# A change to a kernel

A Trainium2 kernel in raw Bass. Each change is traced through the code before it is run; then its result is given, and at the end why.

## The inputs

From the reference program:

~~~python
D_MODEL = 1024
BATCH = 1
SEQ = 512
DEPTH = 2
HEAD_DIM = 64
N_Q_HEADS = 8
N_KV_HEADS = 2
ATTN_WIDTH = N_Q_HEADS * HEAD_DIM
KV_WIDTH = N_KV_HEADS * HEAD_DIM
LRU_HEADS = 4
LRU_WIDTH = LRU_HEADS * HEAD_DIM
CONV_GROUPS = 4
CONV_WIDTH = CONV_GROUPS * HEAD_DIM
MIX_WIDTH = ATTN_WIDTH + LRU_WIDTH + CONV_WIDTH
IN_SPLITS = (ATTN_WIDTH, KV_WIDTH, KV_WIDTH, LRU_WIDTH, LRU_WIDTH, CONV_WIDTH, CONV_WIDTH, CONV_WIDTH)
IN_PROJ_WIDTH = sum(IN_SPLITS)
WINDOW = 128
BLOCK = 128
LRU_CONV_K = 4
SHORT_CONV_K = 3
LRU_C = 8.0
D_FF = ((8 * D_MODEL // 3 + 127) // 128) * 128
N_SUBLAYERS = 3
N_MOD = 3 * N_SUBLAYERS
EPS = 1e-6
NEG_INF = -1e30
GRID_W = 64
CTX_LEN = 256
N_MIXERS = 4
QBLOCK = 128
ROPE_BASE = 10000.0
LN_EPS = 1e-5
RMS_EPS = 1e-6
NEG_INF_2 = -1e30
DEEPNORM_ALPHA = (2.0 * DEPTH) ** 0.25
DEEPNORM_BETA = (8.0 * DEPTH) ** -0.25
MLA_HEADS = 16
MLA_NOPE_DIM = 64
MLA_ROPE_DIM = 32
MLA_V_DIM = 64
MLA_Q_LORA = 384
MLA_KV_LORA = 256
NA_HEADS = 16
NA_ROWS = 8
def setup_inputs(seed=0):
    out = dict(first_inputs(seed))
    for name, value in second_inputs(seed + 1).items():
        if name != "x":
            out[name + "_2"] = value
    return out
def setup_inputs(seed=0):
    import zlib
    import numpy as np
    out = dict(_drawn_inputs(seed))
    spreads = {}
    factors = {'attn_sinks': 2.971,
     'lru_gate_a_b': 8.0,
     'lru_gate_x_b': 8.0,
     'g_final': 2.831,
     'ctx_2': 5.454,
     'ada_b_2': 8.0,
     'ffn_conv_b_2': 37.583,
     'mla_q_norm_2': 8.0,
     'mla_kv_norm_2': 8.0,
     'mla_w_qb_2': 4.497,
     'na_rpb_2': 64.0}
    for name, (base, spread) in spreads.items():
        noise = np.random.default_rng([zlib.crc32(name.encode()), seed]).standard_normal(out[name].shape)
        drawn = base * np.exp(spread * noise) if base else spread * noise
        out[name] = jnp.asarray(drawn.astype(out[name].dtype))
    for name, factor in factors.items():
        out[name] = (out[name] * factor).astype(out[name].dtype)
    return out
~~~

## The kernel

This version passes the check below. Parts that the changes do not touch are left out, as marked.

~~~python
import numpy as np
import concourse.bass as bass
from concourse import mybir
F32 = mybir.dt.float32
F32R = mybir.dt.float32r
ACT = mybir.ActivationFunctionType
ALU = mybir.AluOpType
AX_X = mybir.AxisListType.X
ds = bass.ds
P = 128
D = 1024
S = 512
C = 256
# ... lines 14 to 17 left out
HALVES = ((0, 12), (12, FC - 12))
# ... lines 19 to 25 left out
NQ, HD = 8, 64
EPS_RMS, EPS_LN = 1e-6, 1e-5
ALPHA = (2.0 * DEPTH) ** 0.25
NEG = -1e30
# ... lines 30 to 32 left out
Q32 = 32
SUM_SLOTS = 12
T = C + S
NH = 16
PER = 4
LQ, LKV, NOPE, ROPE = 384, 256, 64, 32
DQ = NOPE + ROPE
GRID, NA_ROWS, NA_COLS, QC, KC_ = 64, 8, 16, 16, 32
ROWS = S // GRID
# ... lines 42 to 45 left out
        self.at = {}
# ... lines 47 to 51 left out
class Chain:
    def __init__(self, eng, sem):
        self.eng, self.sem, self.n = eng, sem, 0
    def step(self, ins):
        ins.then_inc(self.sem, 1)
        self.n = self.n + 1
        return self.n
    def wait(self, value):
        self.eng.wait_ge(self.sem, value)
    def link(self, ins):
        self.wait(self.step(ins))
    def loop(self, count, per, body, unroll=0):
# ... lines 64 to 103 left out
def gu_step(w, half, norm_first, gemv=None, lanes=1, conv=None, N=S, ctx=False):
    k0, n = HALVES[half]
    wp = weight_panels(w)
    return dict(kind="gu", iters=n // 2, shapes=[(KD, 2 * P)] * 2, n=n, wait_h=norm_first, gemv=gemv, lanes=lanes, conv=conv, k0=k0, N=N, ctx=ctx,
                dma=lambda i, j: [(None, wp[:, :, ds((j if conv is None else 1 - j) * FF + k0 * P + (i * 2 if j else i) * (P if j else 2 * P), 2 * P)])],
                totals=dict(g_read=n // 2, product=n // 2, hid_hi=n // 2, hid_lo=n // 2,
# ... lines 110 to 112 left out
SUMS = {None: {}, "ln": {}, "square": dict(squared=KD, square_summed=1), "mean": dict(mean_summed=1)}
# ... lines 114 to 117 left out
    return dict(squared=KD - n, pre_summed=1)
def ctx_in_of(i, j):
    return ((0,), (1, 2), (3,), (4, 5), (6,), (7,), (), ())[2 * i + j]
def dn_step(w, half, gate, gemv=None, lanes=1, N=S, ctx=False, sums=None, turns_rows=False, ctx_in=None):
    k0, nk = HALVES[half]
    wp = weight_panels(w)
    return dict(kind="dn", iters=KD // 2, shapes=[(nk, P)] * 2, nk=nk, gate=gate, gemv=gemv, lanes=lanes, N=N, ctx=ctx, sums=sums, turns_rows=turns_rows, ctx_in=ctx_in,
                dma=lambda i, j: [(None, wp[:, k0:k0 + nk, ds(j * P + i * (2 * P), P)])],
                totals=dict(down0=KD // 2, down1=KD // 2, **(squares_before_tail(1) if sums == "square" else SUMS[sums]),
                            **(dict(hc_tr=KD // 2, hc_in=KD // 2) if turns_rows else {}), **(dict(h_full=KD, h_hi=KD, h_ready=KD) if ctx_in else {})))
def proj_step(dma, gate, ctx_gate=None, sums=None, order=tuple(range(KD))):
    return dict(kind="proj", iters=2, shapes=[(KD, 2 * P)] * 2, gate=gate, ctx_gate=ctx_gate, sums=sums, order=order, N=S, ctx=False,
                dma=dma, totals=dict(proj0=2, proj1=2, **(squares_before_tail(2) if sums == "square" else SUMS[sums])))
# ... lines 131 to 168 left out
def mla_in_step(a):
    wp = weight_panels(a["mla_w_in_2"][0])
    spans = [(0, 256), (256, 512), (512, 640)]
    def dma(i, j):
        if j < 3:
            return [(None, wp[:, :, spans[j][0]:spans[j][1]])]
        return [(("cols", q * ROPE, ROPE), wp[:, :, LQ + LKV:LQ + LKV + ROPE]) for q in range(PER)]
    return dict(kind="mla_in", iters=1, shapes=[(KD, hi - lo) for lo, hi in spans] + [(KD, P)],
                dma=dma,
                totals=dict(low_out=4, low_sq=5, low_sum=2, low_dev=2, low_made=2, low_spread=2, low_full=5, low_hi=5, low_lo=5,
                            pe_rot=1, pe_key=1, rope_in=48))
def mla_step(a):
    wq, wkv = weight_panels(a["mla_w_qb_2"][0]), weight_panels(a["mla_w_kvb_2"][0])
    n = NH // PER
    pairs, units = PER // 2 * 6, PER * 6
    def dma(i, j):
        w, per, first, second = ((wq, DQ, NOPE, ROPE), (wkv, P, NOPE, HD))[j]
# ... lines 186 to 195 stand in the diff
NA_PANELS = [("qk", 0), ("v", 0)] + [p for i in range(3) for p in (("qk", 2 * i + 1), ("v", i + 1), ("qk", 2 * i + 2))] + [("qk", 7)]
NA_N, NA_ALL = 8, 8 * (NH // PER)
NA_FIRST = 6
BIAS_AHEAD = 3
CTX_SLOTS = [n % 4 for n in range(18)] + [(n + 2) % 4 for n in range(18, 38)]
def na_step(a):
    w = weight_panels(a["na_w_qkv_2"][0])
    def dma(i, j):
# ... lines 204 to 206 left out
        return [(("cols", c * P, P), w[:, :, c * D + n * P:c * D + (n + 1) * P]) for c in range(2)]
    n = NH // PER
    return dict(kind="na", iters=1, shapes=[(KD, 2 * P)] * len(NA_PANELS), dma=dma,
                totals=dict(fill_made=na_made(32), fill_out=33, bias_in0=PER // 2 * n * 16 * ROWS, bias_in1=PER // 2 * n * 16 * ROWS,
# ... lines 211 to 243 left out
def norm_step(mode, A, B=None, N=S, ctx=False, dst="h", then=None, fused=False):
    tot = {}
    if mode != "mod_h":
        tot.update(deviation=1)
    if mode == "ln_x":
        tot.update(centred=KD)
# ... lines 250 to 253 left out
    if mode in ("rms_x", "ln_x"):
        tot.update(x_new=KD)
    if mode in ("rms_h", "mod_h") or then:
        tot.update(h_full=KD, h_hi=KD, h_ready=KD)
    return dict(kind="norm", mode=mode, A=A, B=B, N=N, ctx=ctx, dst=dst, then=then, fused=fused, totals=tot)
def rms_step(then, tail, mods, g=None):
# ... lines 260 to 262 left out
        tot.update(half_used=1, half_added=1, squared=2 * n, square_summed=2)
    if g is not None:
        tot.update(x_new=KD)
    return dict(kind="rms", then=then, tail=tail, mods=mods, g=g, totals=tot)
# ... lines 267 to 270 left out
        tot.update(half_used=2)
    return dict(kind="ln", tail=tail, A=A, B=B, then=then, totals=tot)
def end_step(tail, g, b):
    return dict(kind="end", tail=tail, affine=(g, b),
                totals=dict(half_used=1, half_added=1, row_tr=8, row_copied=8, mean_made=2, row_squared=4, deviation=2, o_out=4, affine_in=32))
def mods_step(need, lo, hi, plus=(), half=()):
    return dict(kind="mods", need=need, spans=[(lo, hi, lo)] if isinstance(lo, int) else lo, plus=plus, half=half, totals={})
# ... lines 278 to 285 left out
        before = steps[-1] if l else None
# ... lines 287 to 310 left out
def mixer_step(a, l):
# ... lines 312 to 323 left out
    return dict(kind="mixer", iters=1, shapes=[(KD, 2 * P)] * 8, dma=dma, l=l, w=a["w_in"][l],
                totals=dict(in_evac=13, mix_fill=5, lconv=2, gates_mm=2, gates_r=2, gates_i=2, lru_t=1, lru_m=1, lru_q=1, lru_a=1, lru_s=1, v_turned=1, v_in=1,
# ... lines 326 to 336 left out
def build(nc, a, out):
    rows = vector_rows(a)
    col, at = {}, 0
# ... lines 340 to 385 left out
    for before, st in zip(streams, streams[1:]):
# ... lines 387 to 389 left out
    for before, st in zip(PLAN, PLAN[1:]):
        st["pre"] = before if before["kind"] in ("rms", "ln") else None
    totals = Counts()
# ... lines 393 to 397 left out
    place = [0]
    def sb(name, shape, dt=F32, at=None):
        size = 4 * int(np.prod(shape[1:]))
        off = place[0] if at is None else at
        if at is None:
            place[0] += -(-size // 32) * 32
        assert base + off + size <= nc.sbuf_usable_end, (name, base + off + size, nc.sbuf_usable_end)
        return nc.alloc_sbuf_tensor_at(name, shape, dt, offset=base + off)
# ... lines 406 to 408 left out
    h_at = place[0]
# ... lines 410 to 417 left out
    hid = place[0]
    hid_hi = sb("hid_hi", [P, 12 * S], F32R)
    hid_lo = sb("hid_lo", [P, 12 * S], F32R)
    tmp = place[0]
    gate_t = sb("gate_t", [P, 2, S])
    prod_t = sb("prod_t", [P, 2, S])
    squares = sb("squares", [P, 8, S], at=tmp)
    unit_t = sb("unit_t", [P, 2, S])
    full_t = sb("full_t", [P, 2, S])
    rstd = sb("rstd", [P, S])
    modc = sb("modc", [P, MOD_COLS])
    colv = sb("colv", [P, row_tiles * P])
# ... lines 430 to 436 stand in the diff
    row_in = sb("row_in", [P, row_tiles, P], at=hid)
    x_rows = sb("x_rows", [P, 4, D], at=hid + 4096)
    g_first = [g_raw[:, n, :, :] for n in range(2)]
    g_first += [sb(f"g_first_{n}", [P, KD, GP], at=hid + 20480 + 8192 * n)[:, :, :] for n in range(3)]
    g_first += [sb(f"g_first_{n + 5}", [P, KD, GP], at=at)[:, :, :] for n, at in enumerate((tmp, tmp + 8192, hc_at))]
    squares_c = sb("squares_c", [P, 8, C], at=hid + 32768)
    squares_h = sb("squares_h", [P, 8, S], at=h_at + 4 * KD * S)
    raw_more = [sb(f"raw_more{n}", [P, 2048], at=hid + 12288 + 24576 * n) for n in range(2)]
    row_squares = sb("row_squares", [P, D], at=h_at + 4 * KD * S)
    c_in = sb("c_in", [3 * KD, P], at=h_at + 4 * KD * S + 4 * D)
    c_rows = sb("c_rows", [P, 2, D], at=tmp + 8192)
    x_turned = sb("x_turned", [P, 4, D], at=h_at)
    affine = sb("affine", [P, 2, D], at=h_at + 16384)
    x_out = sb("x_out", [P, 4, D], at=g_raw_at)
    mq = sb("mq", [P, 4, S], at=hid)
    mk = sb("mk", [P, S], at=hid + 8192)
# ... lines 453 to 476 left out
    ch_hi = sb("ch_hi", [P, KD * C], F32R, at=hid)
    ch_lo = sb("ch_lo", [P, KD * C], F32R, at=hid + 8192)
# ... lines 479 to 482 left out
    low = sb("low", [P, 5, T], at=hid)
    low_pe = sb("low_pe", [P, T], at=tmp)
    low_squares = (sb("low_squares_q", [P, 3, T], at=spare), sb("low_squares_kv", [P, 2, T], at=hid + 16384 + 15360 + 9216))
    qn = sb("qn", [P, 2, S], at=h_at)
    qr = (sb("qr_even", [P, S], at=h_at + 4096), sb("qr_odd", [P, S], at=g_raw_at + 14336))
    qt = (sb("qt_even", [P, S], at=h_at + 6144), sb("qt_odd", [P, S], at=g_raw_at + 16384))
# ... lines 489 to 495 stand in the diff
    half_t = lambda n, g, h, t: prob_t[n % 2][:, g, 0:t * P].rearrange("p (t h q) -> p h t q", h=2, q=HD)[:, h, :, :]
    prob = (sb("prob_even", [P, 2, T], at=spare + 6144), sb("prob_odd", [P, 2, T], at=g_raw_at + 8192))
    o_lat = sb("o_lat", [P, KD, S], at=hid)
    o_ctx = sb("o_ctx", [P, KD, C], at=tmp)
    lat_hi = sb("lat_hi", [P, KD * S], F32R, at=hid + 16384)
    lat_lo = sb("lat_lo", [P, KD * S], F32R, at=hid + 32768)
    oc_hi = sb("oc_hi", [P, KD * C], F32R, at=hid)
    oc_lo = sb("oc_lo", [P, KD * C], F32R, at=hid + 8192)
    turns = sb("turns", [P, 2, S], at=tmp + 8192)
    turned = sb("turned", [P, S], at=tmp + 12288)
# ... lines 506 to 509 left out
    nq = sb("nq", [P, 2, S], at=g_raw_at)
    nk = sb("nk", [P, 2, T], at=g_raw_at + 4096)
# ... lines 512 to 523 left out
    ps_all = nc.alloc_psum_tensor("ps_all", [P, 8, S], F32)
    ps_g, ps_u, ps_d = ps_all[:, 0:2, :], ps_all[:, 2:4, :], ps_all[:, 4:6, :]
# ... lines 526 to 533 left out
    ps_mod, ps_s = ps_all[:, 6, :], ps_all[:, 7, :]
# ... lines 535 to 543 left out
    sem = {n: nc.alloc_semaphore(n) for n in names}
# ... lines 545 to 562 left out
    def half(k, h):
        return slice(k * S + h * HT, k * S + (h + 1) * HT)
# ... lines 565 to 571 left out
    def w_view(t, slot, shape):
        nk, n = shape
        return t[:, slot, 0:nk * n].rearrange("p (k n) -> p k n", n=n)
    def ahead(st, i, j, last):
        per = len(st["shapes"])
# ... lines 577 to 587 left out
    def part_view(t, st, j, part):
        nk = st["shapes"][j][0] // 2
# ... lines 590 to 595 left out
        slot, (nk, n) = raw_slot(st, i, j), st["shapes"][j]
        t = raw[:, slot, :] if slot < 2 else raw_more[slot - 2]
        return t[:, 0:nk * n].rearrange("p (k n) -> p k n", n=n)
    def raw_part(st, i, j, part):
        nk = st["shapes"][j][0] // 2
        return raw_view(st, i, j)[:, part * nk:(part + 1) * nk, :]
    def raw_need(st, i, j):
        if in_parts(st):
            return st["raw_at"][i, j][1]
        per = 16 * sum(st["n_dma"][j % 2::2])
# ... lines 606 to 610 left out
    def _(sp):
# ... lines 612 to 638 left out
        def load_rows(part):
            pieces = [(name, ap, t) for t in range(row_tiles) for name, ap in rows if max(col[name], t * P) < min(col[name] + ap.shape[0], (t + 1) * P)]
            per = -(-len(pieces) // 6)
# ... lines 642 to 656 left out
        for st in PLAN:
# ... lines 658 to 668 left out
            elif st["kind"] == "mixer":
# ... lines 670 to 675 left out
                for m, name in enumerate(("lru_gate_a_w", "lru_gate_x_w")):
                    for h in range(4):
                        q = HD * (h % 2)
                        sp.wait_ge(sem["consts"], 4)
                        if l:
                            sp.wait_ge(sem["gates_i"], b["gates_i"])
                        sp.dma_start(gate_w[q:q + HD, m, h // 2, q:q + HD], a[name][l, h]).then_inc(sem["misc_in"], 16)
                for j in range(2, 8):
                    load_panel(st, 0, j)
            elif st["kind"] == "mla_in":
# ... lines 686 to 688 left out
                sp.dma_start(turns[:, 0, :], a["k_rope"][0]).then_inc(sem["rope_in"], 16)
                sp.dma_start(turns[:, 1, :], a["k_rope"][1]).then_inc(sem["rope_in"], 16)
                sp.dma_start(turn_m[:, :], a["k_turn"]).then_inc(sem["rope_in"], 16)
            elif st["kind"] == "na":
                def biases(i, pair):
                    if i:
                        sp.wait_ge(sem["bias_made"], b["bias_made"] + i * 16 - 8 * (1 - pair))
                    for g in range(2):
                        h = PER * i + 2 * pair + g
                        for row in range(ROWS):
                            dst = bias_w[pair][row * QC:(row + 1) * QC, g, :, :].rearrange("q m n -> q (m n)")
                            sp.dma_start(dst, wide[:, (h * 15 + 7 - row) * WIDE:(h * 15 + 7 - row + ROWS) * WIDE]).then_inc(sem[f"bias_in{pair}"], 16)
                def bands(i):
                    sp.wait_ge(sem["fill_out"], b["fill_out"] + (8 * i + 4 if i else 3))
                    for j in range(4):
                        for row in range(ROWS):
                            p0, q0 = (row % 4) * KC_, (row % 2) * GRID + BAND[j]
                            sp.dma_start(nvb[i % 2][p0:p0 + KC_, j, row // 4, :], nv[i % 2][q0:q0 + KC_, 2 + row // 2, :]).then_inc(sem["band_in"], 16)
# ... lines 707 to 764 left out
            sp.wait_ge(sem["o_out"], b["o_out"] + t + 1)
            sp.dma_start(out[0].rearrange("(t p) n -> p t n", p=P)[:, t, :], x_out[:, t, :]).then_inc(sem["stored"], 16)
        sp.wait_ge(sem["stored"], 64)
        sp.wait_ge(sem["wide_in"], 16 * 2 * QC)
    @block.gpsimd
    def _(pool):
        pool.memset(mean_m[:, :], 1.0 / D).then_inc(sem["consts"], 1)
        pool.memset(eps[:, 0:1], EPS_RMS).then_inc(sem["consts"], 1)
        pool.memset(eps[:, 1:2], EPS_LN).then_inc(sem["consts"], 1)
        pool.memset(gate_w[:, :, :, :], 0.0).then_inc(sem["consts"], 1)
        pool.memset(table[:, :, :], 0.0).then_inc(sem["table_zero"], 1)
        def split_lo(target):
# ... lines 777 to 786 left out
            nk = st["shapes"][j][0]
# ... lines 788 to 800 left out
        for st in PLAN:
# ... lines 802 to 828 left out
            elif st["kind"] == "na":
                def made(u):
                    i, m = u // NA_N, u % NA_N
                    pair, j = m // 4, m % 4
                    if j == 0:
                        pool.wait_ge(sem[f"bias_in{pair}"], b[f"bias_in{pair}"] + (i + 1) * (2 * 16 * ROWS))
# ... lines 835 to 890 left out
        act.wait_ge(sem["consts"], 4)
# ... lines 892 to 963 left out
    def mixer_act(st, b, act, split_hi):
        l = st["l"]
        dest = dict(lx=lx[:, :, :], q0=mq[:, 0:2, :], q1=mq[:, 2:4, :], sc=sct, sx=sxt, sb=sbt, lg=lg)
        def evac(j):
            act.wait_ge(sem["panel_used"], st["p0"] + j + 1)
            pair = (ps_g, ps_u)[j % 2]
# ... lines 970 to 975 left out
        def fill_out(f):
# ... lines 977 to 1004 left out
        def keep(i):
            act.wait_ge(sem["at_o"], b["at_o"] + 2 * i + 2)
            nc.scalar.activation(mq[:, i, :], ps_s[:, :], ACT.Copy).then_inc(sem["y_at"], 1)
# ... lines 1008 to 1020 left out
        nc.scalar.activation(mv[:, :, :].rearrange("p a b -> p (a b)"), ps_s[:, :], ACT.Copy).then_inc(sem["v_in"], 1)
# ... lines 1022 to 1059 left out
    def mla_in_act(st, b, act, split_hi):
# ... lines 1061 to 1064 left out
        def square(k0, k1):
            act.wait_ge(sem["low_out"], b["low_out"] + (k1 + 1) // 2)
# ... lines 1067 to 1069 left out
        def deviation(n):
            act.wait_ge(sem["low_sum"], b["low_sum"] + n + 1)
            nc.scalar.activation(low_dev[n], low_stats[n][:, 0:T // P], ACT.Sqrt, scale=float(D) / (LQ, LKV)[n], bias=eps[:, 0:1]).then_inc(sem["low_dev"], 1)
# ... lines 1073 to 1075 left out
        for j in range(3):
# ... lines 1077 to 1081 left out
            ins.then_inc(sem["low_out"], 1)
# ... lines 1083 to 1088 left out
        act.wait_ge(sem["rope_in"], 48)
        nc.scalar.activation(low_pe[:, C:T], ps_u[:, 0, :], ACT.Copy)
        nc.scalar.activation(low_pe[:, 0:C], ps_d[:, 1, 0:C], ACT.Copy).then_inc(sem["low_out"], 1)
# ... lines 1092 to 1099 stand in the diff
    AHEAD = 9
    def fill_at(u):
        f = u + AHEAD
# ... lines 1103 to 1106 left out
    def mla_act(st, b, act, split_hi):
        def fill_out(i, name, bank):
# ... lines 1109 to 1112 left out
            else:
                act.wait_ge(sem["fill_made"], b["fill_made"] + 11 * i + FILLS.index(name) + 1)
# ... lines 1115 to 1134 left out
            ins.then_inc(sem["fill_out"], 1)
        def exps(u, g):
            i, n = u // MLA_N, u % MLA_N
            hp, ctx, q = MLA_PAIRS[n]
            act.wait_ge(sem["s_max"], b["s_max"] + 2 * u + g + 1)
            if u >= 2:
                for h in range(2):
                    act.wait_ge(sem[f"turned{h}"], b[f"turned{h}"] + 2 * u + g - 3)
            at = 8 * (n % 2) + 4 * g
            pair = ps_all[:, 2 * g:2 * g + 2, :].rearrange("p b n -> p (b n)")
# ... lines 1145 to 1147 left out
        def copy(u, g):
# ... lines 1149 to 1153 left out
            nc.scalar.activation(half_t(n, g, 0, t), ps_all[:, 4, 0:t * HD].rearrange("p (t q) -> p t q", q=HD), ACT.Copy).then_inc(sem["copied0"], 1)
        def keep(u):
            i, n = u // MLA_N, u % MLA_N
            hp, ctx, q = MLA_PAIRS[n]
            act.wait_ge(sem["s_weighted"], b["s_weighted"] + u + 1)
            N, to = (C, o_ctx) if ctx else (S, o_lat)
            nc.scalar.activation(to[:, 2 * i + hp, :], ps_all[:, 6, 0:N], ACT.Copy).then_inc(sem["s_kept"], 1)
# ... lines 1161 to 1187 left out
    def na_act(st, b, act, split_hi):
        permuted = dict(j=GRID // QC, q=QC)
        def fill_out(f, bank):
# ... lines 1191 to 1196 left out
                act.wait_ge(sem["fill_made"], b["fill_made"] + na_made(f))
# ... lines 1198 to 1213 left out
            ins.then_inc(sem["fill_out"], 1)
# ... lines 1215 to 1257 left out
    def _(act):
        ch = Chain(act, sem["act_chain"])
# ... lines 1260 to 1315 left out
        for st in PLAN:
# ... lines 1317 to 1331 left out
                act.wait_ge(sem["consts"], 4)
# ... lines 1333 to 1356 left out
                    act.wait_ge(sem["consts"], 4)
# ... lines 1358 to 1439 left out
            elif st["kind"] in ("dn", "proj"):
                N, name, per = st["N"], {"dn": "down", "proj": "proj"}[st["kind"]], KD // 2 // st["iters"]
# ... lines 1442 to 1444 left out
                def one(i, last):
                    for j in range(len(st["shapes"])):
                        if st["sums"] in ("square", "ln") and last and j == 1:
                            break
                        if update and j == 0:
                            for c in range(2):
                                w = ds(i * (2 * N) + c * N, N)
                                act.wait_ge(sem["x_scaled"], update["base"]["x_scaled"] + i * 2 + c + 1)
                                nc.scalar.activation(v[:, w], v[:, w], ACT.Identity, bias=lgb_col[:, ds(i * 2 + c, 1)]).then_inc(sem["x_kept"], 1)
# ... lines 1454 to 1493 left out
    def mixer_pe(st, b, pe, triple, first_panel):
# ... lines 1495 to 1516 left out
        rows_at = lambda g: slice(g * HD, (g + 1) * HD)
        def scores(u):
            i, nh = u // 2, u % 2
            if u == 0:
                pe.wait_ge(sem["in_evac"], b["in_evac"] + 3)
            else:
                pe.wait_ge(sem["at_s_read"], b["at_s_read"] + u)
            if u == 4:
                pe.wait_ge(sem["in_evac"], b["in_evac"] + 5)
# ... lines 1526 to 1536 stand in the diff
            pe.wait_ge(sem["at_p"], b["at_p"] + u + 1)
            for h in range(2):
                pe.wait_ge(sem[f"at_pt{h}"], b[f"at_pt{h}"] + u)
            for s in range(4):
                for j in range(2):
# ... lines 1542 to 1544 left out
                    for kh in range(2):
                        for qh in range(2):
                            ins = nc.tensor.matmul(ps_all[rows_at(kh), 4 + qh, t * HD:(t + 1) * HD], att[rows_at(qh), q, s, j * P + kh * HD:j * P + (kh + 1) * HD],
                                                   diags[rows_at(qh), q, s, rows_at(qh)], start=True, stop=True)
                            if (t, kh) == (7, 1):
                                ins.then_inc(sem[f"at_t{qh}"], 1)
# ... lines 1551 to 1564 left out
        first_panel(st, [ps_g[:, c, :] for c in range(2)]).then_inc(sem["panel_used"], 1)
# ... lines 1566 to 1573 left out
        rows_of(ps_g[:, 1, :], 2, 1).then_inc(sem["panel_used"], 1)
# ... lines 1575 to 1587 left out
    def mla_in_pe(st, b, pe, triple, first_panel, sum_half, spread_half):
# ... lines 1589 to 1602 left out
        for j in range(4):
            pe.wait_ge(sem["w_split_lo"], st["p0"] + j + 1)
            if j >= 2:
                pe.wait_ge(sem["low_out"], b["low_out"] + j - 1)
# ... lines 1607 to 1635 left out
        pe.wait_ge(sem["low_out"], b["low_out"] + 4)
        pe.wait_ge(sem["low_full"], b["low_full"] + 3)
        nc.tensor.matmul(ps_s[:, :], turn_m[:, :], low_pe[:, C:T], start=True, stop=True).then_inc(sem["pe_rot"], 1)
# ... lines 1639 to 1642 left out
    def mla_pe(st, b, pe, triple):
# ... lines 1644 to 1646 left out
        def chunk(o, j, cc, s, by_row=False):
            whi, wlo = (w_view(t, j, st["shapes"][j]) for t in (w_hi, w_lo))
            at, nk = ((0, 3), (3, 2))[j]
# ... lines 1650 to 1661 left out
        def fill(i, name, bank):
# ... lines 1663 to 1665 left out
            cols = lambda c: slice(c * P, (c + 1) * P)
# ... lines 1667 to 1674 left out
            elif name == "rotated":
                pe.wait_ge(sem["fill_out"], b["fill_out"] + outs_upto(i, "q_rope"))
# ... lines 1677 to 1683 left out
            elif name == "ctx_odd":
                chunk(ps[:, 0:C], 0, cols(1), ctx_s).then_inc(sem["panel_used"], 1)
                ins = chunk(ps[:, C:2 * C], 1, cols(1), ctx_s)
# ... lines 1687 to 1690 left out
            ins.then_inc(sem["panel_used" if name == "k_odd" else "fill_made"], 1)
        def scores(u):
            i, n = u // MLA_N, u % MLA_N
            hp, ctx, q = MLA_PAIRS[n]
            if n == 0:
                pe.wait_ge(sem["fill_out"], b["fill_out"] + outs_upto(i, "k_ctx_even"))
# ... lines 1697 to 1722 stand in the diff
            pe.wait_ge(sem["s_shared"], b["s_shared"] + v + 1)
            for h in range(2):
                pe.wait_ge(sem[f"copied{h}"], b[f"copied{h}"] + v)
            blocks = 2 if MLA_PAIRS[n][1] else 6
            for t in range(blocks):
                for kh in range(2):
                    for qh in range(2):
                        rows_, keys_ = slice(qh * HD, (qh + 1) * HD), slice(kh * HD, (kh + 1) * HD)
                        w = slice(t * P + kh * HD, t * P + (kh + 1) * HD)
                        ins = nc.tensor.matmul(ps_all[keys_, 4 + qh, t * HD:(t + 1) * HD], prob[n % 2][rows_, g, w], diag[rows_, n % 2, g, rows_], start=True, stop=True)
                        if t == blocks - 1 and kh:
                            ins.then_inc(sem[f"turned{qh}"], 1)
        def weigh(u):
            i, n = u // MLA_N, u % MLA_N
            hp, ctx, q = MLA_PAIRS[n]
            for h in range(2):
                pe.wait_ge(sem[f"copied{h}"], b[f"copied{h}"] + 2 * u + 2)
            if n == 0:
                pe.wait_ge(sem["fill_out"], b["fill_out"] + outs_upto(i, "v_ctx"))
            if q == 0 and u:
                pe.wait_ge(sem["s_kept"], b["s_kept"] + 4 * i + 2 * hp + ctx)
# ... lines 1744 to 1755 left out
        pe.wait_ge(sem["pe_key"], b["pe_key"])
# ... lines 1757 to 1763 left out
        for u in range(U):
            if u + 1 < U:
                scores(u + 1)
            if u == 0:
                pe.wait_ge(sem["fill_out"], b["fill_out"] + outs_upto(0, "v_ctx"))
# ... lines 1769 to 1772 left out
            if name is not None:
                before = (u + AHEAD - 1) // 12, FILLS[(u + AHEAD - 1) % 12]
                if before[1] == "rotated":
                    pe.wait_ge(sem["q_rot"], b["q_rot"] + before[0] + 1)
                else:
                    pe.wait_ge(sem["fill_out"], b["fill_out"] + outs_upto(*before))
                fill(i, name, 7)
            for c, k in LAT_FILLS.get(u, ()):
                pe.wait_ge(sem["fill_out"], b["fill_out"] + outs_upto(PASSES - 1, "k_odd"))
# ... lines 1782 to 1788 left out
    def na_pe(st, b, pe, triple, sum_squares):
        p0 = st["p0"]
        def fill(f, bank):
# ... lines 1792 to 1794 left out
            for m, part in enumerate(parts):
# ... lines 1796 to 1799 left out
                for k in range(KD):
                    x_in = [t[:, k * S:(k + 1) * S] for t in (h_hi, h_lo)]
                    c_in = [t[:, k * C:(k + 1) * C] for t in (ch_hi, ch_lo)]
                    first, last = k == 0, k == KD - 1
# ... lines 1804 to 1815 left out
                elif m == len(parts) - 1:
                    ins.then_inc(sem["fill_made"], 1)
        def scores(u):
            i, n = u // NA_N, u % NA_N
            pair, j = n // 4, n % 4
            if n == 0:
                pe.wait_ge(sem["fill_out"], b["fill_out"] + (8 * i + 6 if i else 5))
            if n == 4:
                pe.wait_ge(sem["fill_out"], b["fill_out"] + 8 * i + 9)
            if u == 1:
                pe.wait_ge(sem["fill_out"], b["fill_out"] + NA_FIRST)
# ... lines 1827 to 1837 stand in the diff
            for h in range(2):
                pe.wait_ge(sem[f"copied{h}"], b[f"copied{h}"] + u)
            for g in range(2):
                for t in range(4):
                    for kh in range(2):
                        for qh in range(2):
                            rows_, keys_ = slice(qh * HD, (qh + 1) * HD), slice(kh * HD, (kh + 1) * HD)
                            w = slice(t * P + kh * HD, t * P + (kh + 1) * HD)
                            ins = nc.tensor.matmul(ps_all[keys_, 4 + qh, (4 * g + t) * HD:(4 * g + t + 1) * HD], prob_n[rows_, u % 2, g, w], diag_n[rows_, u % 2, g, rows_], start=True, stop=True)
                            if (g, t, kh) == (1, 3, 1):
                                ins.then_inc(sem[f"turned{qh}"], 1)
        def weigh(u):
            i, n = u // NA_N, u % NA_N
            pair, j = n // 4, n % 4
# ... lines 1852 to 1857 left out
            for t in range(4):
                for g in range(2):
                    cc = slice((2 * pair + g) * HD, (2 * pair + g + 1) * HD)
                    v = nv[i % 2][:, t, cc] if t < 2 else nvb[i % 2][:, j, t - 2, cc]
                    ins = nc.tensor.matmul(ps_all[g * HD:(g + 1) * HD, 6, j * P:(j + 1) * P], v, prob_nt[:, u % 2, g, t, :], start=(t == 0), stop=(t == 3))
# ... lines 1863 to 1868 left out
                ln = st["before"]
                pe.wait_ge(sem["centred"], ln["base"]["centred"] + KD)
                sum_squares(ln)
# ... lines 1872 to 1879 stand in the diff
            for c, k in NA_PROJ.get(u, ()):
                pe.wait_ge(sem["fill_out"], b["fill_out"] + 33)
                pe.wait_ge(sem["w_split_lo"], st["following"]["p0"] + 1)
                pe.wait_ge(sem["h_ready"], b["h_ready"] + k + 1)
# ... lines 1884 to 1889 stand in the diff
        weigh(NA_ALL - 1)
    @block.tensor
    def _(pe):
# ... lines 1893 to 1956 left out
        def sums_of(st, b, i, name, last=False):
            N, per = st["N"], KD // 2 // st["iters"]
# ... lines 1959 to 1961 left out
            for j in range(2):
                if st["sums"] == "mean":
                    pe.wait_ge(sem[f"{name}{j}"], b[f"{name}{j}"] + i + 1)
                for c in range(per):
                    k = j * per + c
                    if st["sums"] == "square":
                        pe.wait_ge(sem["squared"], b["squared"] + i * (2 * per) + k + 1)
# ... lines 1969 to 2071 left out
        def end_pe(st):
            b, tail = st["base"], st["tail"]
            nk = tail["nk"]
# ... lines 2075 to 2156 left out
        pe.wait_ge(sem["consts"], 4)
        for st in PLAN:
# ... lines 2159 to 2234 left out
            elif kind == "dn":
                N, p0, nk = st["N"], st["p0"], st["nk"]
# ... lines 2237 to 2369 left out
        V = nc.vector
# ... lines 2371 to 2427 left out
        V = nc.vector
# ... lines 2429 to 2494 left out
        V = nc.vector
# ... lines 2496 to 2539 left out
        ins = nc.vector.tensor_tensor(squares[:, 0, :], squares[:, 0, :], squares[:, k, :], ALU.add)
# ... lines 2541 to 2544 left out
    def mixer_dve(st, b, dve, ch):
        l = st["l"]
        V = nc.vector
# ... lines 2548 to 2611 left out
        def copy(h):
# ... lines 2613 to 2615 left out
            V.tensor_copy(att_t[:, h % 2, :, HD:P], ps_d[:, 1, :].rearrange("p (t q) -> p t q", q=HD)).then_inc(sem["at_pt1"], 1)
# ... lines 2617 to 2655 left out
    def conv_taps(st, b, i, dve, ch, last_one=False, between=None):
        N, p0 = st["N"], st["p0"]
        wc, bc = st["conv"]
        V = nc.vector
        for half, (ready, t_, ps, off) in enumerate((("g_affine", gate_t, ps_g, FC), ("u_affine", prod_t, ps_u, 0))):
# ... lines 2661 to 2682 left out
    def last_columns(st, b, i, dve, ch):
        N, V = st["N"], nc.vector
# ... lines 2685 to 2687 left out
        upto = lambda name: b[name] + (1 if name.startswith(("first", "u_first")) else i + 1)
        def low(c):
            dve.wait_ge(sem[made[c][2]], upto(made[c][2]))
            cols = slice(i * (2 * N) + c * N, i * (2 * N) + (c + 1) * N)
            V.tensor_tensor(hid_lo[:, cols], prod_t[:, c, 0:N], hid_hi[:, cols].bitcast(F32), ALU.subtract).then_inc(sem[made[c][3]], 1)
        for c in range(2):
            affine, product = made[c][:2]
            dve.wait_ge(sem[affine], upto(affine))
            for o, v, tap in ((prod_t[:, c, 1:N], ps_u[:, c, 0:N - 1], 0), (prod_t[:, c, 0:N - 1], ps_u[:, c, 1:N], 2)):
                ch.link(V.scalar_tensor_tensor(o, v, w(tap, c), o, ALU.mult, ALU.add))
            if c == 0:
# ... lines 2699 to 2709 stand in the diff
            dve.wait_ge(sem["low_dev"], b["low_dev"] + n + 1)
            V.reciprocal(low_r[n], low_dev[n]).then_inc(sem["low_made"], 1)
            dve.wait_ge(sem["low_spread"], b["low_spread"] + n + 1)
            for k in range(k0, k1):
# ... lines 2714 to 2722 stand in the diff
        nc.vector.tensor_scalar(o, ident[:, :], s_(3), None, ALU.mult).then_inc(sem["s_shared"], 1)
    def mla_dve(st, b, dve, ch):
        V = nc.vector
        def rotate(i, bank):
            dve.wait_ge(sem["fill_out"], b["fill_out"] + outs_upto(i, "q_rope"))
            o, ps = qt[i % 2][:, :], ps_all[:, bank, :]
            ch.step(V.tensor_tensor(o, qr[i % 2][:, :], turns[:, 0, :], ALU.mult))
            dve.wait_ge(sem["fill_made"], b["fill_made"] + 11 * i + FILLS.index("rotated") + 1)
            ch.link(V.tensor_tensor(ps, ps, turns[:, 1, :], ALU.mult))
            V.tensor_tensor(o, o, ps, ALU.add).then_inc(sem["q_rot"], 1)
        def most(u, g):
# ... lines 2734 to 2736 left out
            pair = ps_all[:, 2 * g:2 * g + 2, :].rearrange("p b n -> p (b n)")
# ... lines 2738 to 2740 left out
            V.tensor_reduce(s_(1), pair[:, C:C + (C if ctx else T)], AX_X, ALU.max, negate=True).then_inc(sem["s_max"], 1)
        def copy(u, g):
            n = u % MLA_N
# ... lines 2744 to 2747 left out
            V.tensor_copy(half_t(n, g, 1, t), ps_all[:, 5, 0:t * HD].rearrange("p (t q) -> p t q", q=HD)).then_inc(sem["copied1"], 1)
        def shares(u, g):
            n = u % MLA_N
            share(dve, ch, lambda t: stat[:, 8 * (n % 2) + 4 * g + t:8 * (n % 2) + 4 * g + t + 1], b["s_exp"] + 2 * u + g + 1, diag[:, n % 2, g, :])
        rotate(0, 5)
        for g in range(2):
# ... lines 2754 to 2759 stand in the diff
            if u and name == "rotated":
                rotate(i, 7)
            more = u + 1 < U
# ... lines 2763 to 2771 left out
    def na_dve(st, b, dve, ch):
        V = nc.vector
        s_ = lambda n, t: stat[:, 8 * (n % 2) + 2 * t:8 * (n % 2) + 2 * t + 2]
        def most(n):
            dve.wait_ge(sem["s_made"], b["s_made"] + n + 1)
            dve.wait_ge(sem["bias_made"], b["bias_made"] + 2 * n + 2)
            pair = ps_all[:, 2 * (n % 2):2 * (n % 2) + 2, :]
            V.tensor_tensor(pair[:, :, C:2 * C], pair[:, :, C:2 * C], bias_m[:, n % BIAS_AHEAD, :, :], ALU.add).then_inc(sem["s_biased"], 1)
# ... lines 2780 to 2782 left out
            V.tensor_reduce(s_(n, 1), pair, AX_X, ALU.max, negate=True).then_inc(sem["s_max"], 1)
# ... lines 2784 to 2788 left out
        def copy(n):
# ... lines 2790 to 2792 left out
            V.tensor_copy(half_nt(n, 1), ps_all[:, 5, :].rearrange("p (u q) -> p u q", q=HD)).then_inc(sem["copied1"], 1)
# ... lines 2794 to 2807 left out
    def _(dve):
        ch = Chain(dve, sem["dve_chain"])
        def gemv(st, slot, i, count):
            g, place = st["gemv"], slot + i * st["lanes"]
            dve.wait_ge(sem[f"gemv_in{slot}"], count)
            dve.wait_ge(sem["gemv_done"], g - PROLOGUE + 1 + place)
# ... lines 2814 to 2829 left out
            add_up(place).then_inc(sem["gemv_done"], 1)
# ... lines 2831 to 2859 left out
        def centre(st):
            b, (buf, N) = st["base"], src(st)
            dve.wait_ge(sem["mean_summed"], b["mean_summed"] + (0 if st["fused"] else 1))
            for k in range(KD):
                v = buf[:, k * N:(k + 1) * N]
                nc.vector.tensor_tensor(v, v, ps_s[:, 0:N], ALU.subtract).then_inc(sem["centred"], 1)
# ... lines 2866 to 2877 left out
        def inner_turn(st):
            dve.wait_ge(sem["deviation"], st["base"]["deviation"] + 1)
            nc.vector.reciprocal(ps_s[:, :], rstd[:, :]).then_inc(sem["r_made"], 1)
        def inner_scaled(st, k):
# ... lines 2882 to 2886 left out
            nc.vector.scalar_tensor_tensor(full_t[:, k % 2, :], v, lgs_col[:, k:k + 1], ps_s[:, :], ALU.mult, ALU.mult).then_inc(sem["h_full"], 1)
            nc.vector.scalar_tensor_tensor(v, v, lga_col[:, k:k + 1], ps_s[:, :], ALU.mult, ALU.mult).then_inc(sem["x_scaled"], 1)
# ... lines 2889 to 2897 left out
            nc.vector.tensor_scalar(full_t[:, k % 2, 0:N], v, at(modc, st["then"][0]), at(modc, st["then"][1]), ALU.mult, ALU.add).then_inc(sem["h_full"], 1)
        def inner_low(st, k):
            b, N = st["base"], st["N"]
            dve.wait_ge(sem["h_hi"], b["h_hi"] + k + 1)
# ... lines 2902 to 2907 stand in the diff
            if st.get("inside"):
                continue
            if kind == "prologue":
                dve.wait_ge(sem["const_in"], 16)
                nc.vector.tensor_reduce(fold[:, :], ident.rearrange("p (q n) -> p n q", n=Q32), AX_X, ALU.add).then_inc(sem["fold_made"], 1)
                dve.wait_ge(sem["c_act"], 1)
                dve.wait_ge(sem["consts"], 4)
# ... lines 2915 to 2927 left out
            elif kind == "norm":
# ... lines 2929 to 2933 left out
                if mode == "ln_x":
                    dve.wait_ge(sem["mean_summed"], b["mean_summed"] + (0 if st["fused"] else 1))
                    for k in range(KD):
                        v = buf[:, k * N:(k + 1) * N]
                        nc.vector.tensor_tensor(v, v, ps_s[:, 0:N], ALU.subtract).then_inc(sem["centred"], 1)
# ... lines 2939 to 3083 left out
def constants():
# ... lines 3085 to 3092 left out
    rope = np.stack([np.cos(ang).T, np.sin(ang).T]).astype(np.float32)
    rope = np.ascontiguousarray(np.concatenate([rope, rope] * PER, 1))
    half = ROPE // 2
# ... lines 3096 to 3099 left out
    mask = np.zeros((P, 3, KC_), np.float32)
    for n, j in enumerate((0, 1, 3)):
# ... lines 3102 to 3105 left out
        mask[:, n, :] = np.tile(np.where(ok, 0.0, NEG), (ROWS, 1))
# ... lines 3107 to 3127 left out
~~~

## The check

Each version is built for the chip and then run in the instruction-level simulator with its race detector on. The run must end, and the outputs must be finite and agree with the reference within bounds. A version can fail by a data race, a semaphore race, a deadlock, NaN or inf, wrong values, a read of memory that it has not written, or a refusal by the build. The simulator fills memory that was never written with NaN and refuses most reads of bytes that still belong to an earlier tile.

## Change 1, to the kernel above

~~~diff
--- before.py
+++ after.py
@@ -186,10 +186,11 @@
         out = []
         for h in range(PER):
             out.append((("cols", h * first, first), w[:, :, ds(i * (PER * per) + h * per, first)]))
-            out.append((("cols", PER * first + h * second, second), w[:, :, ds(i * (PER * per) + h * per + first, second)]))
+            place = h if j else h // 2 + 2 * (h % 2)
+            out.append((("cols", PER * first + place * second, second), w[:, :, ds(i * (PER * per) + h * per + first, second)]))
         return out
     return dict(kind="mla", iters=n, shapes=[(3, PER * DQ), (2, PER * P)], dma=dma,
-                totals=dict(fill_made=11 * n, fill_out=11 * n, q_rot=n,
+                totals=dict(fill_made=11 * n, fill_out=11 * n, q_rot=n, pe_key=1,
                             s_made=pairs * n, s_max=units * n, s_exp=units * n, s_shared=units * n,
                             turned0=units * n, turned1=units * n, copied0=units * n, copied1=units * n,
                             s_weighted=pairs * n, s_kept=PER * n, h_hi=KD - 1, h_ready=KD - 1))
@@ -430,7 +431,7 @@
     c_col = sb("c_col", [P, 3 * KD])
     ident = sb("ident", [P, P])
     mean_m = sb("mean_m", [P, P])
-    eps = sb("eps", [P, 2])
+    eps = sb("eps", [P, 4])
     spare = place[0]
     r_sb = sb("r_sb", [P, S], at=spare + 8192)
     ctx_t = sb("ctx_t", [P, 2, C], at=spare + 8192)
@@ -489,7 +490,8 @@
     qcn = sb("qcn", [P, 2, C], at=h_at + 8192)
     qcr = (sb("qcr_even", [P, C], at=h_at + 10240), sb("qcr_odd", [P, C], at=tmp + 14336))
     kn = sb("kn", [P, 2, T], at=h_at + 11264)
-    kr = sb("kr", [P, T], at=h_at + 17408)
+    kr_lat = (sb("kr_lat_even", [P, S], at=h_at + 17408), sb("kr_lat_odd", [P, S], at=hid + 47104))
+    kr_ctx = (sb("kr_ctx_even", [P, C], at=h_at + 19456), sb("kr_ctx_odd", [P, C], at=tmp + 15360))
     vals = (sb("vals_even", [P, 6, PER * HD], at=g_raw_at), sb("vals_odd", [P, 6, PER * HD], at=h_at + 26624))
     diag = sb("diag", [P, 2, 2, P], at=g_raw_at + 6144)
     prob_t = (sb("prob_t_even", [P, 2, T], at=spare), sb("prob_t_odd", [P, 2, T], at=h_at + 20480))
@@ -1092,8 +1094,6 @@
         split_hi(ahead(st, 0, 3, True))
         for k in (3, 4):
             rounded(k)
-        act.wait_ge(sem["low_out"], b["low_out"] + 4)
-        nc.scalar.activation(kr[:, 0:C], low_pe[:, 0:C], ACT.Copy).then_inc(sem["act_chain"], 1)
     MLA_PAIRS = [(hp, ctx, q) for hp in range(PER // 2) for ctx, n in ((0, 4), (1, 2)) for q in range(n)]
     MLA_N, PASSES = len(MLA_PAIRS), NH // PER
     FILLS = ("q_rope", "q_even", "q_ctx_even", "rotated", "k_even", "k_ctx_even", "v_first", "v_second", "v_ctx", "q_odd", "ctx_odd", "k_odd")
@@ -1526,11 +1526,12 @@
             for m in range(2):
                 n = 2 * nh + m
                 for g in range(2):
-                    q = mq[rows_at(g), i, n * P:(n + 1) * P]
-                    if n == 0:
-                        ins = nc.tensor.matmul(ps_g[:, g, P:2 * P], q, mk[rows_at(g), 0:P], start=True, stop=True)
-                    else:
-                        ins = nc.tensor.matmul(ps_g[:, g, m * 2 * P:(m + 1) * 2 * P], q, mk[rows_at(g), (n - 1) * P:(n + 1) * P], start=True, stop=True)
+                    for qh in range(2):
+                        q = mq[rows_at(g), i, n * P + qh * HD:n * P + (qh + 1) * HD]
+                        if n == 0:
+                            ins = nc.tensor.matmul(ps_g[rows_at(qh), g, P:2 * P], q, mk[rows_at(g), 0:P], start=True, stop=True)
+                        else:
+                            ins = nc.tensor.matmul(ps_g[rows_at(qh), g, m * 2 * P:(m + 1) * 2 * P], q, mk[rows_at(g), (n - 1) * P:(n + 1) * P], start=True, stop=True)
             ins.then_inc(sem["at_s"], 1)
         def turn(u):
             nh, q = u % 2, u % 2
@@ -1697,26 +1698,25 @@
                 pe.wait_ge(sem["q_rot"], b["q_rot"] + i + 1)
             if n == MLA_N // 2:
                 pe.wait_ge(sem["fill_out"], b["fill_out"] + outs_upto(i, "k_odd"))
+            if u == MLA_N // 2:
+                pe.wait_ge(sem["pe_key"], b["pe_key"] + 1)
             if u >= 1:
                 pe.wait_ge(sem["s_exp"], b["s_exp"] + 2 * u)
-            qq = slice(q * P, (q + 1) * P)
             low_rows = lambda g: slice(g * NOPE, (g + 1) * NOPE)
-            rope_rows = lambda g: slice((2 * hp + g) * ROPE, (2 * hp + g + 1) * ROPE)
-            first, second = (lambda g: ps_all[:, 2 * g, C:2 * C]), (lambda g: ps_all[:, 2 * g + 1, :])
+            first, second = (lambda g, h: ps_all[low_rows(h), 2 * g, C:2 * C]), (lambda g, h: ps_all[low_rows(h), 2 * g + 1, :])
+            def quarters(o, q_, k_, start):
+                for g in range(2):
+                    for h in range(2):
+                        ins = nc.tensor.matmul(o(g, h), q_[low_rows(g), q * P + h * NOPE:q * P + (h + 1) * NOPE], k_[low_rows(g), :], start=start, stop=not start)
+                return ins
             if ctx:
-                for g in range(2):
-                    nc.tensor.matmul(first(g), qcn[low_rows(g), hp, qq], kn[low_rows(g), hp, 0:C], start=True, stop=False)
-                for g in range(2):
-                    ins = nc.tensor.matmul(first(g), qcr[i % 2][rope_rows(g), qq], kr[rope_rows(g), 0:C], start=False, stop=True)
+                quarters(first, qcn[:, hp, :], kn[:, hp, 0:C], True)
+                ins = quarters(first, qcr[i % 2], kr_ctx[hp], False)
             else:
-                for g in range(2):
-                    nc.tensor.matmul(second(g), qn[low_rows(g), hp, qq], kn[low_rows(g), hp, C:T], start=True, stop=False)
-                for g in range(2):
-                    nc.tensor.matmul(first(g), qn[low_rows(g), hp, qq], kn[low_rows(g), hp, 0:C], start=True, stop=False)
-                for g in range(2):
-                    nc.tensor.matmul(second(g), qt[i % 2][rope_rows(g), qq], kr[rope_rows(g), C:T], start=False, stop=True)
-                for g in range(2):
-                    ins = nc.tensor.matmul(first(g), qr[i % 2][rope_rows(g), qq], kr[rope_rows(g), 0:C], start=False, stop=True)
+                quarters(second, qn[:, hp, :], kn[:, hp, C:T], True)
+                quarters(first, qn[:, hp, :], kn[:, hp, 0:C], True)
+                quarters(second, qt[i % 2], kr_lat[hp], False)
+                ins = quarters(first, qr[i % 2], kr_ctx[hp], False)
             ins.then_inc(sem["s_made"], 1)
         def turn(u, g):
             n, v = u % MLA_N, 2 * u + g
@@ -1827,11 +1827,14 @@
             if u >= 2:
                 pe.wait_ge(sem["s_exp"], b["s_exp"] + u - 1)
             half = lambda g: slice(g * HD, (g + 1) * HD)
+            queries = lambda qh: slice(j * P + qh * HD, j * P + (qh + 1) * HD)
             for g in range(2):
-                nc.tensor.matmul(ps_all[:, 2 * (u % 2) + g, 0:C], nq[half(g), pair, j * P:(j + 1) * P], nk[half(g), pair, 0:C], start=True, stop=True)
+                for qh in range(2):
+                    nc.tensor.matmul(ps_all[half(qh), 2 * (u % 2) + g, 0:C], nq[half(g), pair, queries(qh)], nk[half(g), pair, 0:C], start=True, stop=True)
             for g in range(2):
                 kk = nk[half(g), pair, C:T].rearrange("p (r n) -> p r n", n=GRID)[:, :, BAND[j]:BAND[j] + KC_]
-                ins = nc.tensor.matmul(ps_all[:, 2 * (u % 2) + g, C:2 * C].rearrange("p (r n) -> p r n", n=KC_), nq[half(g), pair, j * P:(j + 1) * P], kk, start=True, stop=True)
+                for qh in range(2):
+                    ins = nc.tensor.matmul(ps_all[half(qh), 2 * (u % 2) + g, C:2 * C].rearrange("p (r n) -> p r n", n=KC_), nq[half(g), pair, queries(qh)], kk, start=True, stop=True)
             ins.then_inc(sem["s_made"], 1)
         def turn(u):
             pe.wait_ge(sem["s_shared"], b["s_shared"] + u + 1)
@@ -1872,8 +1875,6 @@
         scores(0)
         fill(NA_FIRST, 7)
         for u in range(NA_ALL):
-            if u + 1 < NA_ALL:
-                scores(u + 1)
             if na_fill(u) is not None:
                 pe.wait_ge(sem["fill_out"], b["fill_out"] + u + NA_FIRST + 1)
                 fill(u + NA_FIRST + 1, 7)
@@ -1884,6 +1885,8 @@
                 if c and k == 0:
                     pe.wait_ge(sem["s_exp"], b["s_exp"] + u)
                 proj_part(st["following"], pe, triple, c, k)
+            if u + 1 < NA_ALL:
+                scores(u + 1)
             turn(u)
             if u:
                 weigh(u - 1)
@@ -2699,11 +2702,22 @@
                 dve.wait_ge(sem["g_read"], b["g_read"] + i + 1)
             V.tensor_tensor(prod_t[:, c, 0:N], gate_t[:, c, 0:N], prod_t[:, c, 0:N], ALU.mult).then_inc(sem[product], 1)
             low(c)
-    def rope(dve, ch, o, x_, swapped):
+    def rope_keys(dve, ch, b):
         V = nc.vector
-        ch.step(V.tensor_tensor(o, x_, turns[:, 0, :], ALU.mult))
-        ch.link(V.tensor_tensor(turned[:, :], swapped, turns[:, 1, :], ALU.mult))
-        return V.tensor_tensor(o, o, turned[:, :], ALU.add)
+        mask = [eps[:, 2 + m:3 + m] for m in range(2)]
+        dve.wait_ge(sem["rope_in"], 48)
+        dve.wait_ge(sem["low_out"], b["low_out"] + 4)
+        ch.step(V.scalar_tensor_tensor(kr_lat[0][:, :], low_pe[:, C:T], mask[0], turns[:, 0, :], ALU.mult, ALU.mult))
+        V.tensor_scalar(kr_ctx[0][:, :], low_pe[:, 0:C], mask[0], None, ALU.mult)
+        dve.wait_ge(sem["pe_rot"], b["pe_rot"] + 1)
+        ch.link(V.tensor_tensor(turned[:, :], ps_s[:, :], turns[:, 1, :], ALU.mult))
+        V.scalar_tensor_tensor(kr_lat[0][:, :], turned[:, :], mask[0], kr_lat[0][:, :], ALU.mult, ALU.add).then_inc(sem["pe_key"], 1)
+    def rope_keys_odd(dve, ch):
+        V = nc.vector
+        mask = eps[:, 3:4]
+        ch.link(V.scalar_tensor_tensor(kr_lat[1][:, :], low_pe[:, C:T], mask, turns[:, 0, :], ALU.mult, ALU.mult))
+        V.tensor_scalar(kr_ctx[1][:, :], low_pe[:, 0:C], mask, None, ALU.mult)
+        V.scalar_tensor_tensor(kr_lat[1][:, :], turned[:, :], mask, kr_lat[1][:, :], ALU.mult, ALU.add).then_inc(sem["pe_key"], 1)
     def mla_in_dve(st, b, dve, ch):
         V = nc.vector
         for n, (k0, k1, g) in enumerate(((0, 3, col["q_norm"]), (3, 5, col["kv_norm"]))):
@@ -2714,9 +2728,7 @@
                 for s, r in ((slice(C, T), low_spread[n][0]), (slice(0, C), low_spread[n][1])):
                     ins = V.scalar_tensor_tensor(low[:, k, s], low[:, k, s], colv[:, g + k - k0:g + k - k0 + 1], r, ALU.mult, ALU.mult)
                 ins.then_inc(sem["low_full"], 1)
-        dve.wait_ge(sem["rope_in"], 48)
-        dve.wait_ge(sem["pe_rot"], b["pe_rot"] + 1)
-        rope(dve, ch, kr[:, C:T], low_pe[:, C:T], ps_s[:, :]).then_inc(sem["pe_key"], 1)
+        rope_keys(dve, ch, b)
     def share(dve, ch, s_, ready, o):
         dve.wait_ge(sem["s_exp"], ready)
         ch.link(nc.vector.reciprocal(s_(3), s_(2)))
@@ -2754,6 +2766,7 @@
             most(0, g)
         for g in range(2):
             shares(0, g)
+        rope_keys_odd(dve, ch)
         U = PASSES * MLA_N
         for u in range(U):
             i, name = fill_at(u - 1)
@@ -2902,6 +2915,9 @@
             nc.vector.scalar_tensor_tensor(h_lo[:, k * N:(k + 1) * N], full_t[:, k % 2, 0:N], lbs_col[:, k:k + 1], h_hi[:, k * N:(k + 1) * N].bitcast(F32),
                                            ALU.add, ALU.subtract).then_inc(sem["h_ready"], 1)
         n_gemv = [0, 0]
+        for m in range(2):
+            for q in range(PER):
+                ch.step(nc.vector.memset(eps[q * Q32:(q + 1) * Q32, 2 + m:3 + m], 1.0 - abs(q % 2 - m)))
         for st in PLAN:
             b = st["base"]
             kind = st["kind"]
~~~

### Trace

1. The diff, hunk by hunk.
- `mla_step.dma`: for `j = 0` the rope columns of head `h` go to `place = h // 2 + 2 * (h % 2)`; totals gain `pe_key=1`.
- `eps` grows from `[P, 2]` to `[P, 4]`.
- `kr` is replaced by `kr_lat` (`h_at + 17408`, `hid + 47104`) and `kr_ctx` (`h_at + 19456`, `tmp + 15360`).
- `mla_in_act`: the wait on `low_out + 4` and the copy into `kr[:, 0:C]` are removed.
- Mixer `scores`: each matmul into `ps_g` splits into two 64-partition halves.
- MLA `scores`: `quarters` with 64-row operands, banks 0 to 3, a new wait on `pe_key + 1`.
- NA `scores`: the same split by `qh`, banks 0 to 3.
- NA loop, two hunks: `scores(u + 1)` moves behind `fill` and `proj_part`.
- `rope` becomes `rope_keys` and `rope_keys_odd` on VectorE, called in `mla_in_dve` and `mla_dve`.
- VectorE start: eight memsets of `eps[:, 2:4]`, each through `ch.step`.

2. Permutation and masks. Heads 0, 1, 2, 3 go to places 0, 2, 1, 3, so the 32-row blocks of `qr` hold heads 0, 2, 1, 3. `low_rows(0)` covers heads 0 and 2, and `low_rows(1)` covers heads 1 and 3. The memset value `1.0 - abs(q % 2 - m)` gives 1, 0, 1, 0 for `m = 0` and 0, 1, 0, 1 for `m = 1`. For `hp = 0` blocks 0 and 2 survive, which are heads 0 and 1. For `hp = 1` blocks 1 and 3 survive, heads 2 and 3. That is head `2 * hp + g`, as the old `rope_rows` selected. `low_pe` holds the rope key four times (`for q in range(PER)`) and `constants` tiles the table `* PER`, so the permuted blocks meet the right key and angles.

3. Placement. `kr_lat_even` takes 2048 bytes, 17408 to 19456, and `kr_ctx_even` 1024 bytes up to 20480, the extent of the old 3072-byte `kr`. `kr_ctx_odd` spans `tmp + 15360` to `tmp + 16384`, behind `qcr_odd` (14336 to 15360). `kr_lat_odd` spans `hid + 47104` to `hid + 49152`. That is the last 2048 bytes of `lat_lo` (32768 to 49152), columns 3584 to 4095, chunk `k = 7`. Is chunk 7 written while the keys are still read? The step's totals say `h_hi=KD - 1, h_ready=KD - 1`, seven chunks inside the step. The lines that write `lat_lo` are left out. `low_squares_kv` ends at `hid + 47104`, exactly below. `eps` grows from 8 to 16 bytes inside the same 32-byte rounding, so no address moves.

4. The memsets. They write `eps` columns 2 and 3 at start partitions 0, 32, 64 and 96, while GpSimd writes columns 0 and 1, which are disjoint bytes. Each increments `dve_chain` and `ch.n`. Any later `ch.link` waits for a count of 9 or more, and `share` and the printed `ch.link` calls in the earlier layers supply those. Lines 2831 to 2859 are left out, so whether `ch` is used before this point is not visible. In `rope_keys` the first masked read has no chain wait of its own and relies on those earlier links.

5. `rope_keys`. Call the instructions A (`kr_lat[0]`, `ch.step`), B (`kr_ctx[0]`, no increment), C (`turned`, `ch.link`) and D (`then_inc(pe_key)`). `low_pe` is written by two ScalarE copies, the second with `then_inc(sem["low_out"], 1)`; the new `wait_ge(low_out + 4)` precedes A and B. D reads A's and C's outputs after the link's wait for A and C, which closes the same-engine read-after-write that the Trainium skill, "VectorE: DVE Perf Modes", warns of. All SBUF inputs start at partition 0, and C has one PSUM input, `ps_s`, behind `pe_rot + 1`. B's output is read by TensorE after `pe.wait_ge(sem["pe_key"], b["pe_key"])`. D is issued only after C completes, and B stands ahead of C on the same engine's FIFO queue, so D's increment is the signal that covers B.

6. The removed block. The ScalarE wait on `low_out + 4` was on its own increment, and the `act_chain` increment goes with the copy. The passing code incremented `act_chain` outside `ch.step`; how later `act_chain` values account for it lies in lines left out. The printed `Chain` waits with `wait_ge(self.n)`, and `n` never counted this increment, so removing it makes those values exact, not unreachable.

7. `rope_keys_odd` reads `low_pe`, which sits at `tmp` for 4 × 768 = 3072 bytes. `o_ctx` is also `at=tmp`, `[P, KD, C]`, 1024 bytes per chunk. ScalarE `keep(u)` writes `to[:, 2 * i + hp, :]`, so for `i = 0` it overwrites `low_pe` bytes 0 to 1023 (`hp = 0`) and 1024 to 2047 (`hp = 1`). Is that write ordered after the reads? The first context `keep` is at `u = 5`, the last of pairs (0, 1, 0) and (0, 1, 1), and it waits `s_weighted + 6`. `weigh(5)` waits `copied1 >= 12`. Those increments come from VectorE `copy` instructions in the loop that follows `rope_keys_odd`. The first read is `ch.link`ed, so it completes before them. The second read, `tensor_scalar` on `low_pe[:, 0:C]`, has no increment, but linked instructions in `share` come after it on the same queue and before the later copies. The overwrite is therefore behind both reads. `turned` (`tmp + 12288`) and `turns` (`tmp + 8192`) lie above `o_ctx`, which ends at `tmp + 8192`.

8. `pe_key` counts. `mla_in` adds 1, so the MLA base includes D's increment. `rope_keys_odd` adds the second, matching `pe_key=1`. With `MLA_N = 12`, `hp = 1` first appears at `u = 6`, where PE waits base + 1. The increment needs only `shares(0, g)`, which needs `scores(0)`, so no cycle forms. Both increments come from one engine, separated by links. The next step's base rises by the new total.

9. PSUM groups in MLA `scores`. For `g = 0, h = 0` the `start=True` matmul writes partitions 0 to 63 of bank 1, and `h = 1` writes 64 to 127. The Trainium skill, "PSUM — Partial Sum Buffer", states that the first flag clears bits only on the quadrants written, so `h = 1` leaves the open group of `h = 0` intact. `first` uses banks 0 and 2, `second` banks 1 and 3, and each group is one start and one stop. The same page warns about different row tiles in one bank: rows 0 to 63 (`g = 0`) feed banks 0 and 1 only, rows 64 to 127 banks 2 and 3 only. Outputs are 512 or 256 columns, within a bank.

10. Mixer and NA `scores`. Bank follows `g`, the row tile; `qh` picks the column tile at partition 0 or 64. Every matmul has `start=True, stop=True`, so cleared bits lose no sum. `ins` is the last matmul, and matmuls complete in program order per that page, so one increment suffices.

11. NA reorder. At `u = 0` the order becomes `fill(7)`, `scores(1)`, `turn(0)`. `fill` waits `fill_out + 7`, a count the old code also awaited in this trip, and the ScalarE copy depends on `fill(NA_FIRST, 7)`, already issued. Could `fill_out` sit on ScalarE behind an exponential that needs `scores(u + 1)`? The order in `na_act` is left out. For the late trips, `proj_part` waits `s_exp + u` when `c and k == 0`, meaning unit `u - 1` is read. `scores(u + 1)` uses banks `2 * ((u + 1) % 2)` and waits the same `s_exp + u`. If `proj_part` accumulates in those banks, `scores(u + 1)` would now overwrite it; at `u = 31` no `scores` follows. `NA_PROJ` and the banks of `proj_part` are left out, and the groups spanning `k` were interleaved with `scores` before as well.

12. Weighing. No printed line yields a certain fault. The riskiest new access is the read of `low_pe[:, 0:C]` in `rope_keys_odd` against the `o_ctx` write, closed by `act.wait_ge(sem["s_weighted"], ...)` through `copied1`. Open on unprinted lines are `kr_lat_odd` over chunk 7 of `lat_lo`, supported by `h_hi=KD - 1`, and the NA reorder. The version is expected to pass, with a data race as the likeliest alternative.

Verdict before the run: it passes the check (chance of passing: 66 in 100).

### Result

The version passed the check. It also gave the right result on a Trainium2 chip.

## Why change 1 passed

A near version failed with a data race:

~~~text
RaceCondition: Serialization hazard (Pool instruction with Q7 core 0 writing SBUF partitions 32-47 then Pool instruction with Q7 core 2 writing SBUF partitions 32-47): the earlier instruction is Pool instruction #10 and engine Pool is only synchronized with Pool instructions through #4 when the current instruction issues; two Q7 cores both reading, or both writing, the same 16 SBUF partitions at the same time can corrupt data and hang the Pool engine (seen on trn2 hardware). Make the Pool engine wait for the earlier instruction's completion before it issues the current one.
Earlier instruction:
[cut]
~~~

From that version to this one:

~~~diff
--- before.py
+++ after.py
@@ -771,7 +771,4 @@
     @block.gpsimd
     def _(pool):
-        for m in range(2):
-            for q in range(PER):
-                pool.memset(eps[q * Q32:(q + 1) * Q32, 2 + m:3 + m], 1.0 - abs(q % 2 - m))
         pool.memset(mean_m[:, :], 1.0 / D).then_inc(sem["consts"], 1)
         pool.memset(eps[:, 0:1], EPS_RMS).then_inc(sem["consts"], 1)
@@ -2919,4 +2916,7 @@
                                            ALU.add, ALU.subtract).then_inc(sem["h_ready"], 1)
         n_gemv = [0, 0]
+        for m in range(2):
+            for q in range(PER):
+                ch.step(nc.vector.memset(eps[q * Q32:(q + 1) * Q32, 2 + m:3 + m], 1.0 - abs(q % 2 - m)))
         for st in PLAN:
             b = st["base"]
~~~

The near version wrote the eight mask memsets, `eps[q * Q32:(q + 1) * Q32, 2 + m:3 + m]`, on GpSimd with no wait between them or after them. The message gives the rule: two Q7 cores writing the same 16 SBUF partitions at once can corrupt data and hang the engine. It names core 0, then core 2, on partitions 32-47. The likely pair is a `q = 1` memset (partitions 32 to 63) and a following 128-partition memset such as `mean_m`; the lines are not named. The Trainium skill, "GPSIMD Engine Reference", says consecutive Pool instructions are no barrier between cores. The passing kernel's Pool memsets of `mean_m` and `eps[:, 0:1]` span all 128 partitions, so each core likely keeps its own sixteen.

This version issues the masks as `ch.step(nc.vector.memset(...))`. VectorE has no Q7 cores, columns 2 and 3 are apart from GpSimd's columns 0 and 1, and the first `ch.link` after the eight steps waits for all of them. Which link stands before `rope_keys` is not printed, but the race detector found no mask read too early. The chip run also gave the right result.

The trace in hindsight. Step 4 decided it: the memsets are on VectorE, on disjoint columns, counted on `dve_chain`. It did not name the GpSimd hazard. One slip there: it lists `share` among the links that cover the first masked read, but the printed calls of `share` are in `mla_dve`, after `rope_keys`; a covering link must lie in an earlier step. The printed link in `last_columns` belongs to steps whose place in `PLAN` is left out, so step 4 rested on left-out lines too. Steps 3, 6 and 11 rested on left-out lines: chunk 7 of `lat_lo` under `kr_lat_odd`, the `act_chain` counts, the banks of `proj_part`. The pass and the right result on the chip leave no fault showing in any of the three.

To carry over. On VectorE, check that a chain wait counting those memsets comes before the first read.
